# A change to a kernel

A Trainium2 kernel in raw Bass. Each change is traced through the code before it is run; then its result is given, and at the end why.

## The inputs

From the reference program:

~~~python
D_MODEL = 2048
BATCH = 1
SEQ = 256
DEPTH = 2
N_A_LAYERS = DEPTH // 2
N_B_LAYERS = DEPTH - N_A_LAYERS
Q_BLOCK = 128
ROPE_THETA = 10000.0
NORM_EPS = 1e-6
MLA_HEADS = 12
MLA_NOPE_DIM = 128
MLA_ROPE_DIM = 64
MLA_V_DIM = 128
Q_LORA_RANK = 512
KV_LORA_RANK = 512
DIFF_HEADS = 6
DIFF_HEAD_DIM = 128
DIFF_V_DIM = 2 * DIFF_HEAD_DIM
MEM_TOKENS = 256
MEM_HEADS = 4
MEM_HEAD_DIM = 128
D_FF = 5632
CONV_WIDTH = 3
A_IN_WIDTH = Q_LORA_RANK + KV_LORA_RANK + MLA_ROPE_DIM + MEM_HEADS * MEM_HEAD_DIM
B_IN_WIDTH = DIFF_HEADS * 2 * DIFF_HEAD_DIM + MEM_HEADS * MEM_HEAD_DIM
A_OUT_WIDTH = MLA_HEADS * MLA_V_DIM + MEM_HEADS * MEM_HEAD_DIM
B_OUT_WIDTH = DIFF_HEADS * DIFF_V_DIM + MEM_HEADS * MEM_HEAD_DIM
SHARED_KV_WIDTH = DIFF_HEADS * (2 * DIFF_HEAD_DIM + DIFF_V_DIM)
kernel_name = 'hybrid_mla_diffattn_yoco_convffn'
~~~

## The kernel

This version passes the check below. Parts that the changes do not touch are left out, as marked.

~~~python
import math
from contextlib import ExitStack
import numpy as np
import concourse.bass as bass
from concourse import mybir
P = 128
F32 = mybir.dt.float32
F32R = mybir.dt.float32r
BF16 = mybir.dt.bfloat16
I32 = mybir.dt.int32
ALU = mybir.AluOpType
ACT = mybir.ActivationFunctionType
AX = mybir.AxisListType.X
S = 256
M = 256
TT = S // P
D = 2048
KC = D // P
AH, NOPE, RD = 12, 128, 64
LORA = 512
BH, HD, VD = 6, 128, 256
MH = 4
F = 5632
FC = F // P
EPS = 1e-6
LAMBDA_INIT = 0.8 - 0.6 * math.exp(-0.3)
THETA = 10000.0
SCALE_A = float(NOPE + RD) ** -0.5
SCALE_B = float(HD) ** -0.5
NEG = -3.0e38
R = 4
AHEAD = 3
DSTEPS = KC // 2
LSTEPS = LORA // P // 2
FSTEPS = FC // 2
FJ = F // 512
MEMA, MEMA_T = 0, 0
MEMB, MEMB_T = MEMA + 2 * DSTEPS, MEMA_T + 2
QLAT, QLAT_T = MEMB + 2 * DSTEPS, MEMB_T + 2
KVLAT, KVLAT_T = QLAT + DSTEPS, QLAT_T + 1
KPE, KPE_T = KVLAT + DSTEPS, KVLAT_T + 1
QMEM, QMEM_T = KPE + 1, KPE_T + 1
UQ, UQ_T = QMEM + DSTEPS, QMEM_T + 1
UKV, UKV_T = UQ + 6 * LSTEPS, UQ_T + 6
OA, OA_T = UKV + 6 * LSTEPS, UKV_T + 6
IN0, IN0_T = OA + 4 * DSTEPS, OA_T + 4
OUT0, OUT0_T = IN0 + 2 * FJ * DSTEPS, IN0_T + 2 * FJ
SKV, SKV_T = OUT0 + 4 * FSTEPS, OUT0_T + 4
BQ, BQ_T = SKV + BH * DSTEPS, SKV_T + BH
OB, OB_T = BQ + 4 * DSTEPS, BQ_T + 4
IN1, IN1_T = OB + 4 * DSTEPS, OB_T + 4
OUT1, OUT1_T = IN1 + 2 * FJ * DSTEPS, IN1_T + 2 * FJ
STEPS, TILES = OUT1 + 4 * FSTEPS, OUT1_T + 4
GROUPS = [("C", 3), ("N", 8), ("N", 8), ("N", 2), ("N", 2), ("C", 1), ("C", 6), ("N", 8),
# ... lines 55 to 57 left out
GAIN_ROWS = {}
# ... lines 59 to 61 left out
    GAIN_ROWS[_name] = _row
    _row += _n
N_GAIN = _row
N_SMALL = 9 + 4 + 4 + 1 + TT
ROUND = 1.5 * 2.0 ** 23
TWO_PI = (6.28125, float(np.float32(np.round((2 * math.pi - 6.28125) * 2 ** 20) / 2 ** 20)), None)
TWO_PI = TWO_PI[:2] + (2 * math.pi - TWO_PI[0] - TWO_PI[1],)
SIN_MAX = 3.1415925
def groups_before(phase, kind=None):
    return sum(n for k, n in GROUPS[:phase] if kind in (None, k))
def val(const, per, i):
    return const if i is None else i * per + const
def program(nc, x_in, mem_in, positions, inv_freq, w, vec, out):
    with ExitStack() as ctx:
        sem = lambda name: ctx.enter_context(nc.semaphore(name))
        base = 16512
        def at(name, shape, dt, offset):
            return nc.alloc_sbuf_tensor_at(name, shape, dt, offset=base + offset)
        KB = 1024
# ... lines 81 to 96 left out
        gain_rows = at("gain_rows", [P, P], F32, H0 + 80 * KB)
        conv_rows = at("conv_rows", [2 * FC, 2, 4, P], F32, H0 + 81 * KB)
        lam_rows = at("lam_rows", [P, 4, P], F32, H0 + 85 * KB)
        freq = at("freq", [P, 96], F32, H0 + 87 * KB)
# ... lines 101 to 128 left out
        hT_hi = at("hT_hi", [P, FC, S], F32R, H0)
        hT_lo = at("hT_lo", [P, FC, S], F32R, H0 + 44 * KB)
        scratch = at("scratch", [P, 2, 4, S], F32, M0)
        conv = at("conv", [P, 2, 4, 2 * FC], F32, M0 + 8 * KB)
# ... lines 133 to 141 left out
        ssp = at("ssp", [P, 2, 8], F32, m + 4224)
# ... lines 143 to 146 left out
        pos_i = at("pos_i", [P, TT], I32, m + 4544)
        pos_f = at("pos_f", [P, TT], F32, m + 4576)
        assert m + 4608 + base <= 229344
        ps = ctx.enter_context(nc.psum_tensor("ps", [P, 8, 512], F32))
        w_landed = [sem(f"w_landed{k}") for k in range(R)]
        small_landed = sem("small_landed")
        mem_landed = [sem(f"mem_landed{t}") for t in range(2)]
        x_landed = [sem(f"x_landed{t}") for t in range(TT)]
        gain_landed = sem("gain_landed")
        out_stored = sem("out_stored")
        hi_ready = sem("hi_ready")
        lo_ready = sem("lo_ready")
        step_used = sem("step_used")
        pair_act = sem("pair_act")
        pair_dve = sem("pair_dve")
# ... lines 162 to 188 left out
        gate_ready = sem("gate_ready")
        h_ready = sem("h_ready")
        h_hi = sem("h_hi")
        h_lo = sem("h_lo")
        ostd_ready = sem("ostd_ready")
        ITEMS_A = [("mla", h) for h in range(AH)] + [("mem", h) for h in range(MH)]
        ITEMS_B = [("diff", h) for h in range(BH)] + [("mem", h) for h in range(MH)]
# ... lines 196 to 252 left out
            sp.wait_ge(out_stored, 64)
        @blk.gpsimd
        def _(pool):
            for name, rows in vec["rows"]:
                r0 = GAIN_ROWS[name]
                pool.dma_start(gain_rows[r0:r0 + rows.shape[0], :], rows).then_inc(small_landed, 16)
            for layer in range(2):
                pool.dma_start(conv_rows[:, layer, 0:3, :],
                               vec["conv_w"][layer].rearrange("j (c p) -> c j p", p=P))\
                    .then_inc(small_landed, 16)
                pool.dma_start(conv_rows[:, layer, 3, :],
                               vec["conv_b"][layer].rearrange("(c p) -> c p", p=P))\
                    .then_inc(small_landed, 16)
            for k in range(4):
                pool.dma_start(lam_rows[:, k, :], vec["lambda"][k].partition_broadcast(P))\
                    .then_inc(small_landed, 16)
            pool.dma_start(freq[:, :], inv_freq.partition_broadcast(P)).then_inc(small_landed, 16)
            for t in range(TT):
                pool.dma_start(pos_i[:, t:t + 1],
                               positions[t * P:(t + 1) * P].rearrange("(p a) -> p a", a=1))\
                    .then_inc(small_landed, 16)
            nc.gpsimd.memset(ident[:, :], 0.0).then_inc(pool_step, 1)
            nc.gpsimd.memset(ident_b[:, :], 0.0).then_inc(pool_step, 1)
            nc.gpsimd.memset(mask_b[:, :], 0.0).then_inc(pool_step, 1)
            pool.wait_ge(pool_step, 3)
            for t in (ident, ident_b):
                nc.gpsimd.affine_select(out=t[:, :], in_=t[:, :], compare_op=ALU.not_equal,
                                        fill=1.0, base=0, pattern=[[-1, P]], channel_multiplier=1)\
                    .then_inc(consts_ready, 1)
            nc.gpsimd.affine_select(out=mask_b[:, :], in_=mask_b[:, :], compare_op=ALU.is_ge,
                                    fill=NEG, base=0, pattern=[[-1, P]], channel_multiplier=1)\
                .then_inc(consts_ready, 1)
            nc.gpsimd.memset(eps[:, :], EPS).then_inc(consts_ready, 1)
            pool.wait_ge(tr_copied, 3)
            pool.wait_ge(trig_ready, 1)
            pool.wait_ge(lam_prod, 1)
            pool.dma_start(gain_o[:, :], vec["a_post"].partition_broadcast(P))\
                .then_inc(gain_landed, 16)
            for k, (name, dst, step) in enumerate((("ffn_post0", gain_f, OUT0),
                                                   ("b_post", gain_o, OUT0),
                                                   ("ffn_post1", gain_f, OUT1))):
                if dst is gain_f:
                    pool.wait_ge(step_used, step)
                else:
                    pool.wait_ge(step_used, SKV)
                pool.dma_start(dst[:, :], vec[name].partition_broadcast(P)).then_inc(gain_landed, 16)
        @blk.tensor
        def _(pe):
            def release(tile_no, per=0, i=None):
                if tile_no >= 2:
                    pe.wait_ge(pair_act, val(tile_no - 1, per, i))
                    pe.wait_ge(pair_dve, val(tile_no - 1, per, i))
            def product(s0, steps, tile_no, xhi, xlo, parts, width=512, chunks=2, per=0, i=None,
                        per_t=0):
                release(tile_no, per_t, i)
                pair = 2 * (tile_no % 2)
                for k in range(steps):
                    pe.wait_ge(lo_ready, val(s0 + k + 1, per, i))
                    slot = (s0 + k) % R
                    for c in range(chunks):
                        wh = w_hi[:, slot, c * width:(c + 1) * width]
                        wl = w_lo[:, slot, c * width:(c + 1) * width]
                        ch = k * chunks + c
                        seen = set()
                        for mode, bank, o0, on, tok, cols in parts:
                            dst = ps[:, pair + bank, o0:o0 + on]
                            first = ch == 0 and bank not in seen
                            seen.add(bank)
                            last = ch == steps * chunks - 1
                            a_hi, a_lo = xhi[:, ch, tok], xlo[:, ch, tok]
                            pairs = [(a_hi, cols(wh)), (a_hi, cols(wl)), (a_lo, cols(wh))]
                            if mode == "T":
                                pairs = [(b, a) for a, b in (pairs[0], pairs[2], pairs[1])]
                            for q, (st, mv) in enumerate(pairs):
                                mm = nc.tensor.matmul(dst, st, mv, start=first and q == 0,
                                                      stop=last and q == 2, skip_group_check=True)
                    mm.then_inc(step_used, 1)
            whole = lambda n: (lambda a: a[:, 0:n])
            every = slice(0, S)
            tok_t = [slice(0, P), slice(P, S)]
            def n_parts(width=512):
                return [("N", t, 0, width, tok_t[t], whole(width)) for t in range(TT)]
            def t_parts():
                return [("T", k // 2, 256 * (k % 2), 256, every,
                         (lambda a, k=k: a[:, k * P:(k + 1) * P])) for k in range(4)]
# ... lines 338 to 370 left out
            def rope_transpose(bank, blocks, rope_no):
                pe.wait_ge(rope_ready, rope_no)
                for k, src in enumerate(blocks):
                    mm = nc.tensor.transpose(ps[:, bank, P * k:P * (k + 1)], src, ident[:, :])
                mm.then_inc(tr_ready, 1)
                done["C"] += 1
# ... lines 377 to 508 left out
                    rope_transpose(5, qpe_blocks, 7)
            pair_count[0] = OA_T
            attend(ITEMS_A, kmT_a, vm_a, 0)
            def wide_product(s0, t0, steps, xhi, xlo):
                with pe.Fori(0, 2) as i:
                    for j in range(2):
                        product(s0 + j * steps, steps, t0 + j, xhi, xlo, n_parts(),
                                per=2 * steps, i=i, per_t=2)
            def ffn(s_in, t_in, s_out, t_out, diag_no):
                norm_transpose(x, KC, diag_no)
                pe.wait_ge(tr_lo, done["N"])
                with pe.Fori(0, FJ) as i:
                    for j in range(2):
                        product(s_in + j * DSTEPS, DSTEPS, t_in + j, xT_hi, xT_lo, t_parts(),
                                per=2 * DSTEPS, i=i, per_t=2)
                pe.wait_ge(h_lo, h_count[0] + FJ)
                h_count[0] += FJ
                wide_product(s_out, t_out, FSTEPS, hT_hi, hT_lo)
            h_count = [0]
            pe.wait_ge(o_lo, items_done[0])
            wide_product(OA, OA_T, DSTEPS, xT_hi, xT_lo)
# ... lines 530 to 575 left out
            ffn(IN1, IN1_T, OUT1, OUT1_T, 7)
        @blk.scalar
        def _(act):
            for t in range(TT):
                act.dma_start(x[:, t, :], x_in[t * P:(t + 1) * P, :]).then_inc(x_landed[t], 16)
            n_split = [0]
            count = {"C": 0, "N": 0, "tr": 0, "sq": 0, "std": 0}
            def split(s, per=0, i=None):
                width = 768 if UQ <= s < UKV and i is None else 1024
                act.wait_ge(w_landed[s % R], val(16 * (s // R + 1), 16 * per // R, i))
                if s >= R:
                    act.wait_ge(step_used, val(s - R + 1, per, i))
                nc.scalar.activation(w_hi[:, s % R, 0:width], w_raw[:, s % R, 0:width], ACT.Copy)\
                    .then_inc(hi_ready, 1)
            def splits_to(s):
                for k in range(n_split[0], min(s, STEPS)):
                    split(k)
                n_split[0] = min(s, STEPS)
            def root(n, width):
                count["std"] += 1
                act.wait_ge(ss_ready, count["std"])
                nc.scalar.activation(nrm[:, 2:4], nrm[:, 0:2], ACT.Sqrt, bias=eps[:, :],
                                     scale=1.0 / width).then_inc(std_ready, 1)
            squared = scratch[:, :, :, :].rearrange("p a b c -> p (a b c)").bitcast(BF16)
            unused = lambda k, n: squared[:, 1024 * k:1024 * k + n]
# ... lines 601 to 606 left out
            def split_transposes(chunks, targets):
                for g in range(chunks // 2):
                    count["tr"] += 1
                    act.wait_ge(tr_ready, count["tr"])
                    for g0, hi in targets:
                        for c in range(2):
                            ch = 2 * g + c
                            a = nc.scalar.activation(hi[:, ch, :], ps[:, 4 + g % 4, 256 * c:256 * c + S],
                                                     ACT.Copy, scale=gcol[:, g0 + ch:g0 + ch + 1])
                    a.then_inc(tr_hi, 1)
# ... lines 617 to 699 left out
            def attend(items, first_item, scale):
                t0 = first_item
                is_b = first_item > 0
                def exps(t):
                    kind, h = items[t]
                    act.wait_ge(max_ready, t0 + t + 1)
                    if t >= 2:
                        act.wait_ge(pT_ready, t0 + t - 1)
                    sc = scale if kind != "mem" else SCALE_B
                    for j in range(2 if kind == "diff" else 1):
                        b = 2 * (t % 2) + j if is_b else t % 4
                        cuts = ((0, 256), (256, 512)) if kind == "mem" else ((0, P), (P, 3 * P))
                        for q, (a, z) in enumerate(cuts):
                            e = nc.scalar.activation(
                                probs[:, t % 2, j, a:z], ps[:, b, a:z], ACT.Exp, scale=sc,
                                bias=stat[:, t % 4, 2 * j + q:2 * j + q + 1],
                                accum_out=sums[:, t % 4, 2 * j + q:2 * j + q + 1])
                    e.then_inc(e_ready, 1)
                def copy_pT(t):
                    kind, h = items[t]
                    act.wait_ge(pT_ready, t0 + t + 1)
                    if t >= 2:
                        act.wait_ge(o_ready, t0 + t - 1)
                    n = 512 if kind == "mem" else 3 * P
                    nc.scalar.activation(pT[:, t % 2, 0:n], ps[:, 4 + t % 2, 0:n], ACT.Copy)\
                        .then_inc(pT_copied, 1)
                def output(t):
                    kind, h = items[t]
                    act.wait_ge(o_ready, t0 + t + 1)
                    src = ps[:, 6 + t % 2, :]
                    if kind == "diff":
                        for q in range(TT):
                            a = nc.scalar.activation(
                                unused(2 * (t % 2) + q, VD), src[:, VD * q:VD * (q + 1)], ACT.Square,
                                accum_out=osum[:, 0, 2 * h + q:2 * h + q + 1])
                        a.then_inc(o_hi, 1)
                    else:
                        ch = h if kind == "mla" else 12 + h
                        nc.scalar.activation(xT_hi[:, ch, :], src[:, 0:S], ACT.Copy).then_inc(o_hi, 1)
                for t in range(len(items) + 2):
                    if t < len(items):
                        exps(t)
                    if 1 <= t <= len(items):
                        copy_pT(t - 1)
                    if t >= 2:
                        output(t - 2)
            sums = stat[:, :, 4:8]
            attend(ITEMS_A, 0, SCALE_A)
            def wide_epilogue(s0, t0, steps):
                assert n_split[0] == s0 + AHEAD
                def turn(i):
                    for j in range(2):
                        for k in range(steps):
                            if s0 + (2 * i + j) * steps + k + AHEAD < STEPS if s0 == OUT1 else True:
                                split(s0 + j * steps + k + AHEAD, 2 * steps, i)
                        act.wait_ge(step_used, val(s0 + (j + 1) * steps, 2 * steps, i))
                        for u in range(TT):
                            a = nc.scalar.activation(
                                unused(2 * j + u, 512), ps[:, 2 * ((t0 + j) % 2) + u, :], ACT.Square,
                                accum_out=ssp[:, u, bass.ds(i * 2 + j, 1)])
                        a.then_inc(pair_act, 1)
                if s0 == OUT1:
                    for i in range(2):
                        turn(i)
                else:
                    with act.Fori(0, 2) as i:
                        turn(i)
                n_split[0] = s0 + 4 * steps + AHEAD
            pieces = [0]
            def residual_norm(last=False):
                root(4, D)
                if last:
                    return
                cols = []
                for q in range(4):
                    pieces[0] += 1
                    act.wait_ge(x_piece, pieces[0])
                    t, half = q // 2, q % 2
                    a = nc.scalar.activation(unused(q, 1024), x[:, t, half * 1024:(half + 1) * 1024], ACT.Square,
                                             accum_out=ssp[:, t, half:half + 1])
                a.then_inc(sq_ready, 1)
                root(2, D)
            def ffn_epilogues(layer, s_in, t_in, g_count):
                assert n_split[0] == s_in + AHEAD
                with act.Fori(0, FJ) as i:
                    for j in range(2):
                        for k in range(DSTEPS):
                            split(s_in + j * DSTEPS + k + AHEAD, 2 * DSTEPS, i)
                        act.wait_ge(step_used, val(s_in + (j + 1) * DSTEPS, 2 * DSTEPS, i))
                        for m4 in range(4):
                            ch = i * 4 + (m4 + j * FC)
                            a = nc.scalar.activation(
                                scratch[:, j, m4, :],
                                ps[:, 2 * ((t_in + j) % 2) + m4 // 2, 256 * (m4 % 2):256 * (m4 % 2) + S],
                                ACT.Identity, scale=conv[:, layer, 2, bass.ds(ch, 1)],
                                bias=conv[:, layer, 3, bass.ds(ch, 1)])
                        a.then_inc(pair_act, 1)
                        if j == 0:
                            act.wait_ge(pair_dve, val(t_in + 1, 2, i))
                            nc.scalar.activation(scratch[:, 0], scratch[:, 0],
                                                 ACT.Gelu_apprx_tanh).then_inc(gate_ready, 1)
                        else:
                            act.wait_ge(h_ready, val(g_count + 1, 1, i))
                            nc.scalar.activation(hT_hi[:, bass.ds(i * 4, 4), :], scratch[:, 1],
                                                 ACT.Copy).then_inc(h_hi, 1)
                n_split[0] = s_in + 2 * FJ * DSTEPS + AHEAD
            wide_epilogue(OA, OA_T, DSTEPS)
            residual_norm()
            split_transposes(KC, [(GAIN_ROWS["ffn_pre"], xT_hi)])
# ... lines 809 to 852 left out
        def _(dve):
            linked = [0]
            def link(ins, base=0):
                linked[0] += 1
                ins.then_inc(dve_link, 1)
                dve.wait_ge(dve_link, base + linked[0])
            n_split = [0]
            count = {"N": 0, "sq": 0, "std": 0, "gain": 0, "rope": 0}
            def split(s, per=0, i=None):
                width = 768 if UQ <= s < UKV and i is None else 1024
                dve.wait_ge(hi_ready, val(s + 1, per, i))
                nc.vector.tensor_tensor(w_lo[:, s % R, 0:width], w_raw[:, s % R, 0:width],
                                        w_hi[:, s % R, 0:width].bitcast(F32), ALU.subtract)\
                    .then_inc(lo_ready, 1)
            def splits_to(s):
                for k in range(n_split[0], min(s, STEPS)):
                    split(k)
                n_split[0] = min(s, STEPS)
            def sums(parts):
                nc.vector.reduce_sum(nrm[:, 0:2], ssp[:, :, 0:parts], axis=AX).then_inc(ss_ready, 1)
            def inverse_std():
                count["std"] += 1
                dve.wait_ge(std_ready, count["std"])
                link(nc.vector.reciprocal(nrm[:, 4:6], nrm[:, 2:4]))
            def diagonal(dst):
# ... lines 878 to 881 left out
            def norm(parts, dst=diag):
                count["sq"] += 1
                dve.wait_ge(sq_ready, count["sq"])
                sums(parts)
                inverse_std()
                diagonal(dst)
            def split_transposes(chunks, targets):
                for g in range(chunks // 2):
                    count["N"] += 1
                    dve.wait_ge(tr_hi, count["N"])
                    for g0, hi, lo in targets:
                        for c in range(2):
                            ch = 2 * g + c
                            d = nc.vector.scalar_tensor_tensor(
                                out=lo[:, ch, :], in0=ps[:, 4 + g % 4, 256 * c:256 * c + S],
                                scalar=gcol[:, g0 + ch:g0 + ch + 1], in1=hi[:, ch, :].bitcast(F32),
                                op0=ALU.mult, op1=ALU.subtract)
                    d.then_inc(tr_lo, 1)
            dve.wait_ge(small_landed, 16 * N_SMALL)
            link(nc.vector.tensor_copy(pos_f[:, :], pos_i[:, :]))
            for t in range(TT):
                d = nc.vector.tensor_scalar(angle[:, t, :], freq[:, :], pos_f[:, t:t + 1], None,
# ... lines 904 to 1059 left out
                        output(t - 3)
            attend(ITEMS_A, 0, SCALE_A)
            def wide_epilogue(s0, t0, steps, y, gain):
                assert n_split[0] == s0 + AHEAD
                count["gain"] += 1
                def turn(i):
                    for j in range(2):
                        for k in range(steps):
                            if s0 + (2 * i + j) * steps + k + AHEAD < STEPS if s0 == OUT1 else True:
                                split(s0 + j * steps + k + AHEAD, 2 * steps, i)
                        if j == 0:
                            dve.wait_ge(gain_landed, 16 * count["gain"])
                        dve.wait_ge(pair_act, val(t0 + j + 1, 2, i))
                        pr = 2 * ((t0 + j) % 2)
                        cols = bass.ds(i * 1024 + 512 * j, 512)
                        nc.vector.tensor_tensor(
                            y[:, :, cols], ps[:, pr:pr + 2, :],
                            gain[:, cols].unsqueeze(1).to_broadcast([P, TT, 512]), ALU.mult)\
                            .then_inc(pair_dve, 1)
                if s0 == OUT1:
                    for i in range(2):
                        turn(i)
                else:
                    with dve.Fori(0, 2) as i:
                        turn(i)
                n_split[0] = s0 + 4 * steps + AHEAD
            def residual(y, t_end):
                dve.wait_ge(pair_dve, t_end)
                sums(4)
                inverse_std()
                for q in range(4):
                    t, half = q // 2, q % 2
                    cols = slice(half * 1024, (half + 1) * 1024)
                    nc.vector.scalar_tensor_tensor(
                        out=x[:, t, cols], in0=y[:, t, cols], scalar=nrm[:, 4 + t:5 + t],
                        in1=x[:, t, cols], op0=ALU.mult, op1=ALU.add).then_inc(x_piece, 1)
            def ffn_epilogues(layer, s_in, t_in, g_count):
                assert n_split[0] == s_in + AHEAD
                before = linked[0]
                with dve.Fori(0, FJ) as i:
                    for j in range(2):
                        for k in range(DSTEPS):
                            split(s_in + j * DSTEPS + k + AHEAD, 2 * DSTEPS, i)
                        dve.wait_ge(pair_act, val(t_in + j + 1, 2, i))
                        for shift in (1, 2):
                            for m4 in range(4):
                                ch = i * 4 + (m4 + j * FC)
                                u = ps[:, 2 * ((t_in + j) % 2) + m4 // 2,
                                       256 * (m4 % 2):256 * (m4 % 2) + S - shift]
                                c = scratch[:, j, m4, shift:S]
                                d = nc.vector.scalar_tensor_tensor(
                                    out=c, in0=u, scalar=conv[:, layer, 2 - shift, bass.ds(ch, 1)],
                                    in1=c, op0=ALU.mult, op1=ALU.add)
                            if shift == 1:
                                link(d, i * 2)
                        d.then_inc(pair_dve, 1)
                    dve.wait_ge(pair_dve, val(t_in + 2, 2, i))
                    dve.wait_ge(gate_ready, val(g_count + 1, 1, i))
                    nc.vector.tensor_tensor(scratch[:, 1], scratch[:, 0], scratch[:, 1], ALU.mult)\
                        .then_inc(h_ready, 1)
                    dve.wait_ge(h_hi, val(g_count + 1, 1, i))
                    hs = bass.ds(i * 4, 4)
                    nc.vector.tensor_tensor(hT_lo[:, hs, :], scratch[:, 1], hT_hi[:, hs, :].bitcast(F32),
                                            ALU.subtract).then_inc(h_lo, 1)
                assert linked[0] - before == 2
                linked[0] = before + 2 * FJ
                n_split[0] = s_in + 2 * FJ * DSTEPS + AHEAD
            wide_epilogue(OA, OA_T, DSTEPS, y_o, gain_o)
            residual(y_o, OA_T + 4)
            norm(2)
# ... lines 1130 to 1136 left out
            for j in range(BH):
                splits_to(SKV + (j + 1) * DSTEPS + AHEAD)
                dve.wait_ge(pair_act, SKV_T + j + 1)
                pr = 2 * ((SKV_T + j) % 2)
                nc.vector.tensor_copy(v_b[:, :, j, :], ps[:, pr:pr + 2, 256:512])
# ... lines 1142 to 1174 left out
_INS = ["x", "mem", "positions", "a_attn_norm_pre", "a_w_in", "a_q_norm", "a_w_uq", "a_kv_norm",
        "a_w_ukv", "a_mem_norm", "a_w_mem_kv", "a_w_o", "a_attn_norm_post", "shared_kv_norm",
        "shared_w_kv", "b_attn_norm_pre", "b_w_in", "b_lambda_q1", "b_lambda_k1", "b_lambda_q2",
        "b_lambda_k2", "b_subln", "b_mem_norm", "b_w_mem_kv", "b_w_o", "b_attn_norm_post",
        "ffn_norm_pre", "ffn_w_in", "ffn_conv_w", "ffn_conv_b", "ffn_w_out", "ffn_norm_post"]
def build(nc, a, inv_freq, out):
    w = {n: a[n][0] for n in ("a_w_in", "a_w_uq", "a_w_ukv", "a_w_mem_kv", "a_w_o", "b_w_in",
                              "b_w_mem_kv", "b_w_o")}
    w["shared_w_kv"] = a["shared_w_kv"]
    for layer in range(2):
        w[f"ffn_w_in{layer}"] = a["ffn_w_in"][layer]
        w[f"ffn_w_out{layer}"] = a["ffn_w_out"][layer]
    rows = lambda v: v.rearrange("(c p) -> c p", p=P)
    vec = {
        "rows": [("a_pre", rows(a["a_attn_norm_pre"][0])), ("a_mem", rows(a["a_mem_norm"][0])),
                 ("b_mem", rows(a["b_mem_norm"][0])), ("b_pre", rows(a["b_attn_norm_pre"][0])),
                 ("shared", rows(a["shared_kv_norm"])),
                 ("ffn_pre", a["ffn_norm_pre"].rearrange("l (c p) -> (l c) p", p=P)),
                 ("q_norm", rows(a["a_q_norm"][0])), ("kv_norm", rows(a["a_kv_norm"][0])),
                 ("subln", rows(a["b_subln"][0]))],
        "conv_w": [a["ffn_conv_w"][layer] for layer in range(2)],
        "conv_b": [a["ffn_conv_b"][layer] for layer in range(2)],
        "lambda": [a[n][0] for n in ("b_lambda_q1", "b_lambda_k1", "b_lambda_q2", "b_lambda_k2")],
        "a_post": a["a_attn_norm_post"][0], "b_post": a["b_attn_norm_post"][0],
        "ffn_post0": a["ffn_norm_post"][0], "ffn_post1": a["ffn_norm_post"][1],
    }
    program(nc, a["x"][0], a["mem"][0], a["positions"][0], inv_freq, w, vec, out[0])
def kernel(**inputs):
    import concourse.bacc as bacc
    from concourse.bass_utils import run_bass_kernel_spmd
    nc = bacc.Bacc("TRN2", target_bir_lowering=False, num_devices=1)
    arrays, aps = {}, {}
    for name in _INS:
        v = np.ascontiguousarray(inputs[name])
        arrays[f"in_{name}"] = v
        aps[name] = nc.dram_tensor(f"in_{name}", v.shape, mybir.dt.from_np(v.dtype),
                                   kind="ExternalInput").ap()
    freq = np.concatenate([np.exp(np.float32(-math.log(THETA)) * np.arange(n, dtype=np.float32)
                                  * np.float32(1.0 / n)).astype(np.float32)
                           for n in (RD // 2, HD // 2)])
    arrays["in_freq"] = freq
    f = nc.dram_tensor("in_freq", freq.shape, F32, kind="ExternalInput").ap()
    out = nc.dram_tensor("out_0", (1, S, D), F32, kind="ExternalOutput").ap()
# ... lines 1218 to 1221 left out
~~~

## The check

Each version is built for the chip and then run in the instruction-level simulator with its race detector on. The run must end, and the outputs must be finite and agree with the reference within bounds. A version can fail by a data race, a semaphore race, a deadlock, NaN or inf, wrong values, a read of memory that it has not written, or a refusal by the build. The simulator fills memory that was never written with NaN and refuses most reads of bytes that still belong to an earlier tile. The race detector takes semaphore waits and drains, with what follows from them, as order. Queue order serves between TensorE's matmuls and transposes, except in the row-tile case below; on another engine it does not order a compute instruction's write after an earlier compute instruction's read, whatever the distance. It also counts as data races, when nothing orders them, two engines on one PSUM bank and 32-partition quadrant, reads included; two matmuls from different row tiles of one tiling mode into one bank and quadrant; and two Pool instructions in which different Q7 cores both read or both write the same 16 partitions, the cores being counted from each operand's start partition. A wait on an engine's compute instruction covers its earlier compute instructions. Most reads of SBUF or PSUM bytes last written under another tensor's name are refused, padding included.

## Change 1, to the kernel above

~~~diff
--- before.py
+++ after.py
@@ -30,6 +30,7 @@
 NEG = -3.0e38
 R = 4
 AHEAD = 3
+CUT = 7
 DSTEPS = KC // 2
 LSTEPS = LORA // P // 2
 FSTEPS = FC // 2
@@ -62,7 +63,7 @@
     GAIN_ROWS[_name] = _row
     _row += _n
 N_GAIN = _row
-N_SMALL = 9 + 4 + 4 + 1 + TT
+N_SMALL, N_ROPE = 2, 2 + TT
 ROUND = 1.5 * 2.0 ** 23
 TWO_PI = (6.28125, float(np.float32(np.round((2 * math.pi - 6.28125) * 2 ** 20) / 2 ** 20)), None)
 TWO_PI = TWO_PI[:2] + (2 * math.pi - TWO_PI[0] - TWO_PI[1],)
@@ -150,6 +151,7 @@
         ps = ctx.enter_context(nc.psum_tensor("ps", [P, 8, 512], F32))
         w_landed = [sem(f"w_landed{k}") for k in range(R)]
         small_landed = sem("small_landed")
+        rope_landed = sem("rope_landed")
         mem_landed = [sem(f"mem_landed{t}") for t in range(2)]
         x_landed = [sem(f"x_landed{t}") for t in range(TT)]
         gain_landed = sem("gain_landed")
@@ -253,24 +255,6 @@
             sp.wait_ge(out_stored, 64)
         @blk.gpsimd
         def _(pool):
-            for name, rows in vec["rows"]:
-                r0 = GAIN_ROWS[name]
-                pool.dma_start(gain_rows[r0:r0 + rows.shape[0], :], rows).then_inc(small_landed, 16)
-            for layer in range(2):
-                pool.dma_start(conv_rows[:, layer, 0:3, :],
-                               vec["conv_w"][layer].rearrange("j (c p) -> c j p", p=P))\
-                    .then_inc(small_landed, 16)
-                pool.dma_start(conv_rows[:, layer, 3, :],
-                               vec["conv_b"][layer].rearrange("(c p) -> c p", p=P))\
-                    .then_inc(small_landed, 16)
-            for k in range(4):
-                pool.dma_start(lam_rows[:, k, :], vec["lambda"][k].partition_broadcast(P))\
-                    .then_inc(small_landed, 16)
-            pool.dma_start(freq[:, :], inv_freq.partition_broadcast(P)).then_inc(small_landed, 16)
-            for t in range(TT):
-                pool.dma_start(pos_i[:, t:t + 1],
-                               positions[t * P:(t + 1) * P].rearrange("(p a) -> p a", a=1))\
-                    .then_inc(small_landed, 16)
             nc.gpsimd.memset(ident[:, :], 0.0).then_inc(pool_step, 1)
             nc.gpsimd.memset(ident_b[:, :], 0.0).then_inc(pool_step, 1)
             nc.gpsimd.memset(mask_b[:, :], 0.0).then_inc(pool_step, 1)
@@ -303,11 +287,13 @@
                     pe.wait_ge(pair_act, val(tile_no - 1, per, i))
                     pe.wait_ge(pair_dve, val(tile_no - 1, per, i))
             def product(s0, steps, tile_no, xhi, xlo, parts, width=512, chunks=2, per=0, i=None,
-                        per_t=0):
+                        per_t=0, late=None):
                 release(tile_no, per_t, i)
                 pair = 2 * (tile_no % 2)
                 for k in range(steps):
                     pe.wait_ge(lo_ready, val(s0 + k + 1, per, i))
+                    if late and k == late[0]:
+                        pe.wait_ge(late[1], late[2])
                     slot = (s0 + k) % R
                     for c in range(chunks):
                         wh = w_hi[:, slot, c * width:(c + 1) * width]
@@ -509,11 +495,11 @@
                     rope_transpose(5, qpe_blocks, 7)
             pair_count[0] = OA_T
             attend(ITEMS_A, kmT_a, vm_a, 0)
-            def wide_product(s0, t0, steps, xhi, xlo):
+            def wide_product(s0, t0, steps, xhi, xlo, late=None):
                 with pe.Fori(0, 2) as i:
                     for j in range(2):
                         product(s0 + j * steps, steps, t0 + j, xhi, xlo, n_parts(),
-                                per=2 * steps, i=i, per_t=2)
+                                per=2 * steps, i=i, per_t=2, late=late if j == 0 else None)
             def ffn(s_in, t_in, s_out, t_out, diag_no):
                 norm_transpose(x, KC, diag_no)
                 pe.wait_ge(tr_lo, done["N"])
@@ -521,9 +507,9 @@
                     for j in range(2):
                         product(s_in + j * DSTEPS, DSTEPS, t_in + j, xT_hi, xT_lo, t_parts(),
                                 per=2 * DSTEPS, i=i, per_t=2)
-                pe.wait_ge(h_lo, h_count[0] + FJ)
                 h_count[0] += FJ
-                wide_product(s_out, t_out, FSTEPS, hT_hi, hT_lo)
+                pe.wait_ge(h_lo, h_count[0] - 1)
+                wide_product(s_out, t_out, FSTEPS, hT_hi, hT_lo, (FSTEPS - 2, h_lo, h_count[0]))
             h_count = [0]
             pe.wait_ge(o_lo, items_done[0])
             wide_product(OA, OA_T, DSTEPS, xT_hi, xT_lo)
@@ -576,6 +562,16 @@
             ffn(IN1, IN1_T, OUT1, OUT1_T, 7)
         @blk.scalar
         def _(act):
+            act.dma_start(gain_rows[0:N_GAIN, :], vec["gains"]).then_inc(small_landed, 16)
+            act.dma_start(conv_rows[:, :, :, :].rearrange("c l j p -> c (l j p)"), vec["conv"])\
+                .then_inc(small_landed, 16)
+            act.dma_start(lam_rows[:, :, :].rearrange("p k n -> p (k n)"),
+                          vec["lambda"].partition_broadcast(P)).then_inc(rope_landed, 16)
+            act.dma_start(freq[:, :], inv_freq.partition_broadcast(P)).then_inc(rope_landed, 16)
+            for t in range(TT):
+                act.dma_start(pos_i[:, t:t + 1],
+                              positions[t * P:(t + 1) * P].rearrange("(p a) -> p a", a=1))\
+                    .then_inc(rope_landed, 16)
             for t in range(TT):
                 act.dma_start(x[:, t, :], x_in[t * P:(t + 1) * P, :]).then_inc(x_landed[t], 16)
             n_split = [0]
@@ -590,7 +586,7 @@
             def splits_to(s):
                 for k in range(n_split[0], min(s, STEPS)):
                     split(k)
-                n_split[0] = min(s, STEPS)
+                n_split[0] = max(n_split[0], min(s, STEPS))
             def root(n, width):
                 count["std"] += 1
                 act.wait_ge(ss_ready, count["std"])
@@ -746,25 +742,28 @@
             sums = stat[:, :, 4:8]
             attend(ITEMS_A, 0, SCALE_A)
             def wide_epilogue(s0, t0, steps):
-                assert n_split[0] == s0 + AHEAD
-                def turn(i):
+                splits_to(s0 + AHEAD)
+                lead, end = n_split[0] - s0, min(s0 + 4 * steps + AHEAD, STEPS)
+                def turn(i, static=False):
                     for j in range(2):
                         for k in range(steps):
-                            if s0 + (2 * i + j) * steps + k + AHEAD < STEPS if s0 == OUT1 else True:
-                                split(s0 + j * steps + k + AHEAD, 2 * steps, i)
-                        act.wait_ge(step_used, val(s0 + (j + 1) * steps, 2 * steps, i))
-                        for u in range(TT):
-                            a = nc.scalar.activation(
-                                unused(2 * j + u, 512), ps[:, 2 * ((t0 + j) % 2) + u, :], ACT.Square,
-                                accum_out=ssp[:, u, bass.ds(i * 2 + j, 1)])
-                        a.then_inc(pair_act, 1)
-                if s0 == OUT1:
-                    for i in range(2):
+                            if not static or s0 + (2 * i + j) * steps + k + lead < end:
+                                split(s0 + j * steps + k + lead, 2 * steps, i)
+                            if k + lead + 1 - steps != AHEAD:
+                                continue
+                            act.wait_ge(step_used, val(s0 + (j + 1) * steps, 2 * steps, i))
+                            for u in range(TT):
+                                a = nc.scalar.activation(
+                                    unused(2 * j + u, 512), ps[:, 2 * ((t0 + j) % 2) + u, :],
+                                    ACT.Square, accum_out=ssp[:, u, bass.ds(i * 2 + j, 1)])
+                            a.then_inc(pair_act, 1)
+                if lead == AHEAD and end < STEPS:
+                    with act.Fori(0, 2) as i:
                         turn(i)
                 else:
-                    with act.Fori(0, 2) as i:
-                        turn(i)
-                n_split[0] = s0 + 4 * steps + AHEAD
+                    for i in range(2):
+                        turn(i, static=True)
+                n_split[0] = end
             pieces = [0]
             def residual_norm(last=False):
                 root(4, D)
@@ -780,29 +779,37 @@
                 a.then_inc(sq_ready, 1)
                 root(2, D)
             def ffn_epilogues(layer, s_in, t_in, g_count):
-                assert n_split[0] == s_in + AHEAD
+                splits_to(s_in + CUT)
+                def first_tap(i, j):
+                    act.wait_ge(step_used, val(s_in + (j + 1) * DSTEPS, 2 * DSTEPS, i))
+                    for m4 in range(4):
+                        ch = i * 4 + (m4 + j * FC)
+                        a = nc.scalar.activation(
+                            scratch[:, j, m4, :],
+                            ps[:, 2 * ((t_in + j) % 2) + m4 // 2, 256 * (m4 % 2):256 * (m4 % 2) + S],
+                            ACT.Identity, scale=conv[:, layer, 2, bass.ds(ch, 1)],
+                            bias=conv[:, layer, 3, bass.ds(ch, 1)])
+                    a.then_inc(pair_act, 1)
+                def gate(i):
+                    act.wait_ge(pair_dve, val(t_in + 1, 2, i))
+                    nc.scalar.activation(scratch[:, 0], scratch[:, 0],
+                                         ACT.Gelu_apprx_tanh).then_inc(gate_ready, 1)
+                def hi_half(i):
+                    act.wait_ge(h_ready, val(g_count + 1, 1, i))
+                    nc.scalar.activation(hT_hi[:, bass.ds(i * 4, 4), :], scratch[:, 1],
+                                         ACT.Copy).then_inc(h_hi, 1)
                 with act.Fori(0, FJ) as i:
                     for j in range(2):
                         for k in range(DSTEPS):
-                            split(s_in + j * DSTEPS + k + AHEAD, 2 * DSTEPS, i)
-                        act.wait_ge(step_used, val(s_in + (j + 1) * DSTEPS, 2 * DSTEPS, i))
-                        for m4 in range(4):
-                            ch = i * 4 + (m4 + j * FC)
-                            a = nc.scalar.activation(
-                                scratch[:, j, m4, :],
-                                ps[:, 2 * ((t_in + j) % 2) + m4 // 2, 256 * (m4 % 2):256 * (m4 % 2) + S],
-                                ACT.Identity, scale=conv[:, layer, 2, bass.ds(ch, 1)],
-                                bias=conv[:, layer, 3, bass.ds(ch, 1)])
-                        a.then_inc(pair_act, 1)
-                        if j == 0:
-                            act.wait_ge(pair_dve, val(t_in + 1, 2, i))
-                            nc.scalar.activation(scratch[:, 0], scratch[:, 0],
-                                                 ACT.Gelu_apprx_tanh).then_inc(gate_ready, 1)
-                        else:
-                            act.wait_ge(h_ready, val(g_count + 1, 1, i))
-                            nc.scalar.activation(hT_hi[:, bass.ds(i * 4, 4), :], scratch[:, 1],
-                                                 ACT.Copy).then_inc(h_hi, 1)
-                n_split[0] = s_in + 2 * FJ * DSTEPS + AHEAD
+                            split(s_in + j * DSTEPS + k + CUT, 2 * DSTEPS, i)
+                            ahead = k + CUT + 1 - DSTEPS
+                            if ahead == 3:
+                                first_tap(i, j)
+                            if ahead == 5 and j == 0:
+                                gate(i)
+                            if ahead == 6 and j == 1:
+                                hi_half(i)
+                n_split[0] = s_in + 2 * FJ * DSTEPS + CUT
             wide_epilogue(OA, OA_T, DSTEPS)
             residual_norm()
             split_transposes(KC, [(GAIN_ROWS["ffn_pre"], xT_hi)])
@@ -867,7 +874,7 @@
             def splits_to(s):
                 for k in range(n_split[0], min(s, STEPS)):
                     split(k)
-                n_split[0] = min(s, STEPS)
+                n_split[0] = max(n_split[0], min(s, STEPS))
             def sums(parts):
                 nc.vector.reduce_sum(nrm[:, 0:2], ssp[:, :, 0:parts], axis=AX).then_inc(ss_ready, 1)
             def inverse_std():
@@ -897,7 +904,7 @@
                                 scalar=gcol[:, g0 + ch:g0 + ch + 1], in1=hi[:, ch, :].bitcast(F32),
                                 op0=ALU.mult, op1=ALU.subtract)
                     d.then_inc(tr_lo, 1)
-            dve.wait_ge(small_landed, 16 * N_SMALL)
+            dve.wait_ge(rope_landed, 16 * N_ROPE)
             link(nc.vector.tensor_copy(pos_f[:, :], pos_i[:, :]))
             for t in range(TT):
                 d = nc.vector.tensor_scalar(angle[:, t, :], freq[:, :], pos_f[:, t:t + 1], None,
@@ -1060,29 +1067,32 @@
                         output(t - 3)
             attend(ITEMS_A, 0, SCALE_A)
             def wide_epilogue(s0, t0, steps, y, gain):
-                assert n_split[0] == s0 + AHEAD
+                splits_to(s0 + AHEAD)
+                lead, end = n_split[0] - s0, min(s0 + 4 * steps + AHEAD, STEPS)
                 count["gain"] += 1
-                def turn(i):
+                def turn(i, static=False):
                     for j in range(2):
                         for k in range(steps):
-                            if s0 + (2 * i + j) * steps + k + AHEAD < STEPS if s0 == OUT1 else True:
-                                split(s0 + j * steps + k + AHEAD, 2 * steps, i)
-                        if j == 0:
-                            dve.wait_ge(gain_landed, 16 * count["gain"])
-                        dve.wait_ge(pair_act, val(t0 + j + 1, 2, i))
-                        pr = 2 * ((t0 + j) % 2)
-                        cols = bass.ds(i * 1024 + 512 * j, 512)
-                        nc.vector.tensor_tensor(
-                            y[:, :, cols], ps[:, pr:pr + 2, :],
-                            gain[:, cols].unsqueeze(1).to_broadcast([P, TT, 512]), ALU.mult)\
-                            .then_inc(pair_dve, 1)
-                if s0 == OUT1:
-                    for i in range(2):
+                            if not static or s0 + (2 * i + j) * steps + k + lead < end:
+                                split(s0 + j * steps + k + lead, 2 * steps, i)
+                            if k + lead + 1 - steps != AHEAD:
+                                continue
+                            if j == 0:
+                                dve.wait_ge(gain_landed, 16 * count["gain"])
+                            dve.wait_ge(pair_act, val(t0 + j + 1, 2, i))
+                            pr = 2 * ((t0 + j) % 2)
+                            cols = bass.ds(i * 1024 + 512 * j, 512)
+                            nc.vector.tensor_tensor(
+                                y[:, :, cols], ps[:, pr:pr + 2, :],
+                                gain[:, cols].unsqueeze(1).to_broadcast([P, TT, 512]), ALU.mult)\
+                                .then_inc(pair_dve, 1)
+                if lead == AHEAD and end < STEPS:
+                    with dve.Fori(0, 2) as i:
                         turn(i)
                 else:
-                    with dve.Fori(0, 2) as i:
-                        turn(i)
-                n_split[0] = s0 + 4 * steps + AHEAD
+                    for i in range(2):
+                        turn(i, static=True)
+                n_split[0] = end
             def residual(y, t_end):
                 dve.wait_ge(pair_dve, t_end)
                 sums(4)
@@ -1094,36 +1104,46 @@
                         out=x[:, t, cols], in0=y[:, t, cols], scalar=nrm[:, 4 + t:5 + t],
                         in1=x[:, t, cols], op0=ALU.mult, op1=ALU.add).then_inc(x_piece, 1)
             def ffn_epilogues(layer, s_in, t_in, g_count):
-                assert n_split[0] == s_in + AHEAD
+                splits_to(s_in + CUT)
                 before = linked[0]
-                with dve.Fori(0, FJ) as i:
-                    for j in range(2):
-                        for k in range(DSTEPS):
-                            split(s_in + j * DSTEPS + k + AHEAD, 2 * DSTEPS, i)
-                        dve.wait_ge(pair_act, val(t_in + j + 1, 2, i))
-                        for shift in (1, 2):
-                            for m4 in range(4):
-                                ch = i * 4 + (m4 + j * FC)
-                                u = ps[:, 2 * ((t_in + j) % 2) + m4 // 2,
-                                       256 * (m4 % 2):256 * (m4 % 2) + S - shift]
-                                c = scratch[:, j, m4, shift:S]
-                                d = nc.vector.scalar_tensor_tensor(
-                                    out=c, in0=u, scalar=conv[:, layer, 2 - shift, bass.ds(ch, 1)],
-                                    in1=c, op0=ALU.mult, op1=ALU.add)
-                            if shift == 1:
-                                link(d, i * 2)
-                        d.then_inc(pair_dve, 1)
+                def other_taps(i, j):
+                    dve.wait_ge(pair_act, val(t_in + j + 1, 2, i))
+                    for shift in (1, 2):
+                        for m4 in range(4):
+                            ch = i * 4 + (m4 + j * FC)
+                            u = ps[:, 2 * ((t_in + j) % 2) + m4 // 2,
+                                   256 * (m4 % 2):256 * (m4 % 2) + S - shift]
+                            c = scratch[:, j, m4, shift:S]
+                            d = nc.vector.scalar_tensor_tensor(
+                                out=c, in0=u, scalar=conv[:, layer, 2 - shift, bass.ds(ch, 1)],
+                                in1=c, op0=ALU.mult, op1=ALU.add)
+                        if shift == 1:
+                            link(d, i * 2)
+                    d.then_inc(pair_dve, 1)
+                def gate_times_value(i):
                     dve.wait_ge(pair_dve, val(t_in + 2, 2, i))
                     dve.wait_ge(gate_ready, val(g_count + 1, 1, i))
                     nc.vector.tensor_tensor(scratch[:, 1], scratch[:, 0], scratch[:, 1], ALU.mult)\
                         .then_inc(h_ready, 1)
+                def lo_half(i):
                     dve.wait_ge(h_hi, val(g_count + 1, 1, i))
                     hs = bass.ds(i * 4, 4)
                     nc.vector.tensor_tensor(hT_lo[:, hs, :], scratch[:, 1], hT_hi[:, hs, :].bitcast(F32),
                                             ALU.subtract).then_inc(h_lo, 1)
+                with dve.Fori(0, FJ) as i:
+                    for j in range(2):
+                        for k in range(DSTEPS):
+                            split(s_in + j * DSTEPS + k + CUT, 2 * DSTEPS, i)
+                            ahead = k + CUT + 1 - DSTEPS
+                            if ahead == 3:
+                                other_taps(i, j)
+                            if ahead == 4 and j == 1:
+                                gate_times_value(i)
+                            if ahead == 7 and j == 1:
+                                lo_half(i)
                 assert linked[0] - before == 2
                 linked[0] = before + 2 * FJ
-                n_split[0] = s_in + 2 * FJ * DSTEPS + AHEAD
+                n_split[0] = s_in + 2 * FJ * DSTEPS + CUT
             wide_epilogue(OA, OA_T, DSTEPS, y_o, gain_o)
             residual(y_o, OA_T + 4)
             norm(2)
@@ -1177,6 +1197,10 @@
         "shared_w_kv", "b_attn_norm_pre", "b_w_in", "b_lambda_q1", "b_lambda_k1", "b_lambda_q2",
         "b_lambda_k2", "b_subln", "b_mem_norm", "b_w_mem_kv", "b_w_o", "b_attn_norm_post",
         "ffn_norm_pre", "ffn_w_in", "ffn_conv_w", "ffn_conv_b", "ffn_w_out", "ffn_norm_post"]
+_GAINS = ["a_attn_norm_pre", "a_mem_norm", "b_mem_norm", "b_attn_norm_pre", "shared_kv_norm",
+          "ffn_norm_pre", "a_q_norm", "a_kv_norm", "b_subln"]
+_LAMBDAS = ["b_lambda_q1", "b_lambda_k1", "b_lambda_q2", "b_lambda_k2"]
+_PACKED = _GAINS + _LAMBDAS + ["ffn_conv_w", "ffn_conv_b"]
 def build(nc, a, inv_freq, out):
     w = {n: a[n][0] for n in ("a_w_in", "a_w_uq", "a_w_ukv", "a_w_mem_kv", "a_w_o", "b_w_in",
                               "b_w_mem_kv", "b_w_o")}
@@ -1184,17 +1208,8 @@
     for layer in range(2):
         w[f"ffn_w_in{layer}"] = a["ffn_w_in"][layer]
         w[f"ffn_w_out{layer}"] = a["ffn_w_out"][layer]
-    rows = lambda v: v.rearrange("(c p) -> c p", p=P)
     vec = {
-        "rows": [("a_pre", rows(a["a_attn_norm_pre"][0])), ("a_mem", rows(a["a_mem_norm"][0])),
-                 ("b_mem", rows(a["b_mem_norm"][0])), ("b_pre", rows(a["b_attn_norm_pre"][0])),
-                 ("shared", rows(a["shared_kv_norm"])),
-                 ("ffn_pre", a["ffn_norm_pre"].rearrange("l (c p) -> (l c) p", p=P)),
-                 ("q_norm", rows(a["a_q_norm"][0])), ("kv_norm", rows(a["a_kv_norm"][0])),
-                 ("subln", rows(a["b_subln"][0]))],
-        "conv_w": [a["ffn_conv_w"][layer] for layer in range(2)],
-        "conv_b": [a["ffn_conv_b"][layer] for layer in range(2)],
-        "lambda": [a[n][0] for n in ("b_lambda_q1", "b_lambda_k1", "b_lambda_q2", "b_lambda_k2")],
+        "gains": a["gains"], "conv": a["conv"], "lambda": a["lambda"],
         "a_post": a["a_attn_norm_post"][0], "b_post": a["b_attn_norm_post"][0],
         "ffn_post0": a["ffn_norm_post"][0], "ffn_post1": a["ffn_norm_post"][1],
     }
@@ -1204,11 +1219,19 @@
     from concourse.bass_utils import run_bass_kernel_spmd
     nc = bacc.Bacc("TRN2", target_bir_lowering=False, num_devices=1)
     arrays, aps = {}, {}
-    for name in _INS:
-        v = np.ascontiguousarray(inputs[name])
-        arrays[f"in_{name}"] = v
+    def give(name, v):
+        arrays[f"in_{name}"] = np.ascontiguousarray(v)
         aps[name] = nc.dram_tensor(f"in_{name}", v.shape, mybir.dt.from_np(v.dtype),
                                    kind="ExternalInput").ap()
+    given = {name: np.asarray(inputs[name]) for name in _INS}
+    for name in _INS:
+        if name not in _PACKED:
+            give(name, given[name])
+    rows = [given[n].reshape(-1, P) for n in _GAINS]
+    give("gains", np.concatenate(rows))
+    taps = np.concatenate([given["ffn_conv_w"], given["ffn_conv_b"][:, None]], axis=1)
+    give("conv", taps.reshape(2, 4, 2 * FC, P).transpose(2, 0, 1, 3).reshape(2 * FC, 8 * P))
+    give("lambda", np.concatenate([given[n].reshape(-1) for n in _LAMBDAS]))
     freq = np.concatenate([np.exp(np.float32(-math.log(THETA)) * np.arange(n, dtype=np.float32)
                                   * np.float32(1.0 / n)).astype(np.float32)
                            for n in (RD // 2, HD // 2)])
~~~

### Trace

1. The diff, hunk by hunk:
- `CUT = 7` is added. `N_SMALL` becomes 2, `N_ROPE` is 2+TT = 4, and semaphore `rope_landed` is new.
- Pool loses its input DMAs. ACT issues packed `gain_rows`, `conv_rows` (`small_landed`) and `lam_rows`, `freq`, `pos_i` (`rope_landed`).
- PE `product`/`wide_product` gain `late`; `ffn` waits for one `h_lo` less, then the full count at step FSTEPS-2.
- `splits_to` on ACT and DVE keeps a maximum.
- `wide_epilogue` on both uses `lead`/`end`, with a static form.
- `ffn_epilogues` on both are interleaved with splits; they touch `scratch`, `hT_hi`, `hT_lo`, PSUM banks 0..3, `pair_act`, `pair_dve`, `gate_ready`, `h_ready`, `h_hi`, `h_lo`.
- DVE's first wait moves to `rope_landed`.
- The host packs gains, conv and lambda.

2. Packed gains. Rows are 16·5 + 32 + 4 + 4 + 2 = 122, within 128 partitions. `_GAINS` follows the order of the old `"rows"` list. The order in `GAIN_ROWS` is in left-out lines; nothing printed contradicts it.

3. Packed conv. w is [2,3,11264] and b[:,None] is [2,1,11264], giving [2,4,11264]. The reshape to (2,4,88,128) and transpose(2,0,1,3) give (88,2,4,128), flattened to 88×1024. The destination `"c l j p -> c (l j p)"` has the same order, with taps j=0..2 and bias at j=3 as before. Lambdas concatenate to 512 values, broadcast over `"p (k n)"` with k in the old order. All are F32 with no cast. Positions go from the DRAM dtype to I32; the Trainium skill states that only GpSimd-issued DMA may cast, so an int64 input would matter. Its dtype is not shown, but `from_np` on an input that was copied as index data gives no sign of another width.

4. Who waits for these DMAs? `rope_landed` receives lambda, freq and two positions: 4·16 = 64, equal to `16 * N_ROPE`. That is the full total, so mixed partial completions cannot satisfy it. `small_landed` receives 32 = 16·`N_SMALL`. DVE no longer waits for the gain and conv rows; its printed first uses are `pos_i` and `freq`, both covered. The reader of gain and conv rows and its wait are in left-out PE lines. Pool's first gain DMA still waits `tr_copied`, `trig_ready` and `lam_prod`, which follow consumption of both groups.

5. Pool's removed block contained only DMAs and no wait. The memsets still increment `pool_step` to 3 before the selects.

6. FFN split arithmetic. With CUT=7, DSTEPS=8, `ahead = k`. Entry does splits through s_in+6. Split s_in+6 waits `step_used >= s_in+3`. Can PE reach that? ACT and DVE have both finished their transpose halves beforehand on their queues, and PE waits `tr_lo`, so steps s_in..s_in+2 run. The lo splits for them exist from the preceding phase. No cycle.

7. First trip, j=0. At k=3, splits reach s_in+10, whose wait is s_in+7; `first_tap` waits s_in+8. PE step s_in+7 needs `lo_ready` s_in+8, which DVE gave at k=0. DVE at k=3 waits `pair_act` t_in+1, supplied by that tap. ACT k=5 split s_in+12 waits s_in+9: PE tile t_in+1 releases on t_in. `gate` waits `pair_dve` t_in+1, already given at DVE k=3.

8. j=1: split s_in+15 waits s_in+12; k=3 split s_in+18 waits s_in+15; the tap waits s_in+16. DVE k=4 needs hi split s_in+19 (ACT wait s_in+16), then `gate_times_value` with `gate_ready` from j=0. ACT k=5 split s_in+20 needs PE step s_in+16 of tile t_in+2, which releases on t_in+1: met. ACT k=6 waits `h_ready`, met at DVE k=4; DVE k=7 waits `h_hi`, met at ACT k=6. The order closes in every trip since all bounds advance by 16 steps and 2 tiles.

9. Does delaying `lo_half` expose `scratch[:, 1]` to the next tap? `first_tap(i+1, 1)` waits `step_used` s_in+32. PE's step s_in+23 needs the lo split that DVE issues after `lo_half(i)`; a wait on it covers the earlier read. ACT's own read in `hi_half` is covered through `h_hi`, DVE and the same chain. For `scratch[:, 0]`, the reader on DVE increments `h_ready`, which ACT waits before trip i+1; `gate`'s access is under `gate_ready` in that chain. The row's first column in `gate`, written only by ACT, is ordered through `pair_act` to DVE and `pair_dve` back.

10. `link(d, i * 2)` is called in `other_taps` for j=0 and j=1, still two per trip, waiting before+1+2i and before+2+2i. The assertion of 2 holds. The second shift reads `c` after that wait.

11. Last trip, i=10: splits reach OUT+6, whose ACT wait is `step_used >= OUT+3`. Here PE must begin the output product before the last `lo_half`, which follows split OUT+6 on DVE. Old PE code would wait for all 11; the new wait is `h_count[0] - 1` = 10, supplied at i=9. Tile t_out releases on t_out-1, the j=0 tile of i=10, done. Steps OUT..OUT+2 thus run, and the suspected cycle does not exist. For layer 1 the waits are 21 and 22, and `g_count` in left-out calls should be 11.

12. Chunks under the early start. Step k reads chunks 2k and 2k+1; steps 0..19 read 0..39, written by i=0..9. Steps 20, 21 read 40..43, guarded by `late` at k=20. Tile j=1 and the next i come after it on PE, and the reads follow the wait. `h_hi` precedes `h_lo`, so the hi half is covered.

13. `wide_epilogue` after FFN: lead=7, steps=22, epilogue at k=17. For OUT0, end = s0+91. The last sub-turn splits k with 66+k+7 < 91, so k ≤ 17, ending at s0+90, and `n_split` = s0+91 = SKV+3. For OUT1, end = s0+88, k ≤ 14; the loop still visits k=17 for the epilogue. Slots: per=44 and per=16 are multiples of R, so `16 * per // R` is exact.
First epilogue: splits through s0+24 wait s0+21, and the squares wait s0+22. Afterward k=18..21 need PE steps of tile t0+1, which releases on t0-1. Fine.

14. For OA, lead=3 and DSTEPS=8: the epilogue lands at k=7, the old position; end = IN0+3. The loop form is kept. Nothing else changes there.

15. Squares write `scratch` through `unused` after FFN. They wait `step_used` s0+22, which needs DVE split s0+7 and later, issued after the last `lo_half`. PSUM: ACT and DVE touch the pair only after step completion, with `pair_act` between them, and PE returns to the banks only after both counts. `w_lo` slots are overwritten only after `hi_ready`, which ACT gives after `step_used`. `gain_f` is still loaded at `step_used` OUT, which PE's `xT` reads precede.

16. Weighing. No fault was found in printed lines. The riskiest access is PE reading `hT_lo` while DVE finishes the last group; `late` with `(FSTEPS - 2, h_lo, h_count[0])` closes it. What remains open is the unseen gain order and the unseen waits on `small_landed`. The forecast is that the version passes.

Verdict before the run: it passes the check (chance of passing: 86 in 100).

### Result

The version passed the check.

## Why change 1 passed

A near version failed with a data race:

~~~text
RaceCondition: Single-core race (core 0)
READ(w_raw_52) without proper synchronization with prior op WRITE(w_raw_52) that updates w_landed0 to 1200, but this READ only waited on w_landed0 >= 1184. The prior op is SDMA packets on HWDGE queue of SP (qSPDynamicHW) engines 0,1,2,3,4,5,6,7,8,9,10,11,12,13,14,15 (#298 on engine 0).
[cut]
~~~

From that version to this one:

~~~diff
--- before.py
+++ after.py
@@ -587,5 +587,5 @@
                 for k in range(n_split[0], min(s, STEPS)):
                     split(k)
-                n_split[0] = min(s, STEPS)
+                n_split[0] = max(n_split[0], min(s, STEPS))
             def root(n, width):
                 count["std"] += 1
@@ -875,5 +875,5 @@
                 for k in range(n_split[0], min(s, STEPS)):
                     split(k)
-                n_split[0] = min(s, STEPS)
+                n_split[0] = max(n_split[0], min(s, STEPS))
             def sums(parts):
                 nc.vector.reduce_sum(nrm[:, 0:2], ssp[:, :, 0:parts], axis=AX).then_inc(ss_ready, 1)
~~~

The easiest place to break is the handover from `ffn_epilogues` to `wide_epilogue`. From the constants, `OUT0` = 289. The FFN loops end with `n_split[0]` at `OUT0` + `CUT` = 296, so step 295 is already split. `wide_epilogue` then calls `splits_to(s0 + AHEAD)`, that is 292. The loop is empty, and `n_split[0] = max(n_split[0], min(s, STEPS))` keeps 296, so `lead` is 7 and the next split is step 296.

With `min(s, STEPS)` alone the counter falls back to 292. `lead` becomes 3, and the first `split` of the turn reads step 292 a second time. Its wait is 16·(292 // 4 + 1) = 1184 on `w_landed0`, the value in the message. The write it meets raises `w_landed0` to 1200, which is the load of step 296 into the same slot. The reader is likely ACT's `activation`, since ACT's `split` waits on `w_landed`; the message does not name the engine. DVE's copy of the line had the same fallback; no run isolates it.

The rule that decides it fits the message: a read must be ordered after the prior write of its bytes, by a semaphore wait or a drain, or by what follows from them. Each step must therefore be split exactly once. The simulator pass settles nothing about the chip.

The trace in hindsight. Step 13 decided it: `lead=7`, first new split s0+7, exactly what the near version lost. It took 7 without citing the `max` line that yields it; step 1 only lists "`splits_to` on ACT and DVE keeps a maximum".

Step 13 is false in one range: "k=18..21 need PE steps of tile t0+1". At k=18 split s0+25 waits for `step_used` s0+22, the last count of tile t0; only k=19..21 need tile t0+1. No conclusion changes.

Steps 2, 4 and 15 rested partly on left-out lines: gain-row order, the waits on `small_landed`, what `gain_f` overlays. Step 3 guessed the width of the positions. The result settles these doubts for this check's build and inputs.

To carry over. When a change lets one phase run further ahead than the next phase's `splits_to` target, check that the shared progress counter cannot move backward, by computing the first step that the next phase splits and its semaphore value.
